# A change to a kernel

A Trainium2 kernel in Tile for eight cores. Each change is traced through the code before it is run; then its result is given, and at the end why.

## The inputs

From the reference program:

~~~python
D_MODEL = 1024
BATCH = 1
SEQ = 512
DEPTH = 2
CHUNK = 64
N_MIXERS = 2
EPS = 1e-6
A_HEADS = 16
A_HEAD_DIM = 64
A_KV_HEADS = 2
A_GROUP = A_HEADS // A_KV_HEADS
A_WINDOW = 128
A_WINDOW_CHUNKS = A_WINDOW // CHUNK
ROPE_THETA = 500000.0
ROPE_DIM = A_HEAD_DIM // 4
A_Q_COLS = A_HEADS * A_HEAD_DIM
A_KV_COLS = A_KV_HEADS * A_HEAD_DIM
A_IN_COLS = A_Q_COLS + 2 * A_KV_COLS
R_HEADS = 4
R_QK_DIM = D_MODEL // R_HEADS
R_V_DIM = 2 * D_MODEL // R_HEADS
R_ROT_BASE = 10000.0
R_QK_COLS = R_HEADS * R_QK_DIM
R_V_COLS = R_HEADS * R_V_DIM
R_IN_COLS = 2 * R_QK_COLS + 2 * R_V_COLS
D_FF = 2816
CONV_WIDTH = 3
N_A_LAYERS = (DEPTH + 1) // 2
N_B_LAYERS = DEPTH // 2
kernel_name = "hybrid_swa_sink_retention_convffn"
_drawn_inputs = setup_float32
def setup_float32(seed: int = 0) -> dict:
    key = jax.random.key(0)
    ks = jax.random.split(key, 14)
    f32 = jnp.float32
    def w(k, shape, fan_in):
        return jax.random.normal(k, shape, f32) * (fan_in ** -0.5)
    return {
        "x": jax.random.normal(ks[0], (BATCH, SEQ, D_MODEL), f32),
        "norm1_g": 1.0 + 0.02 * jax.random.normal(ks[1], (DEPTH, D_MODEL), f32),
        "norm2_g": 1.0 + 0.02 * jax.random.normal(ks[2], (DEPTH, D_MODEL), f32),
        "attn_w_qkv": w(ks[3], (N_A_LAYERS, D_MODEL, A_IN_COLS), D_MODEL),
        "attn_w_o": w(ks[4], (N_A_LAYERS, A_Q_COLS, D_MODEL), A_Q_COLS),
        "attn_q_gain": 1.0 + 0.02 * jax.random.normal(ks[5], (N_A_LAYERS, A_HEAD_DIM), f32),
        "attn_k_gain": 1.0 + 0.02 * jax.random.normal(ks[6], (N_A_LAYERS, A_HEAD_DIM), f32),
        "attn_sinks": 0.5 * jax.random.normal(ks[7], (N_A_LAYERS, A_HEADS), f32),
        "ret_w_in": w(ks[8], (N_B_LAYERS, D_MODEL, R_IN_COLS), D_MODEL),
        "ret_w_o": w(ks[9], (N_B_LAYERS, R_V_COLS, D_MODEL), R_V_COLS),
        "ffn_w_up": w(ks[10], (DEPTH, D_MODEL, 2 * D_FF), D_MODEL),
        "ffn_conv_w": w(ks[11], (DEPTH, CONV_WIDTH, 1, 2 * D_FF), CONV_WIDTH),
        "ffn_conv_b": 0.01 * jax.random.normal(ks[12], (DEPTH, 2 * D_FF), f32),
        "ffn_w_down": w(ks[13], (DEPTH, D_FF, D_MODEL), D_FF),
    }
def setup_float32(seed=0):
    import zlib
    import numpy as np
    out = dict(_drawn_inputs(seed))
    spreads = {}
    factors = {'attn_q_gain': 8.0,
     'attn_k_gain': 8.0,
     'attn_sinks': 8.0,
     'ffn_conv_b': 4.667,
     'norm2_g': 2.923}
    for name, (base, spread) in spreads.items():
        noise = np.random.default_rng([zlib.crc32(name.encode()), seed]).standard_normal(out[name].shape)
        drawn = base * np.exp(spread * noise) if base else spread * noise
        out[name] = __import__('jax').numpy.asarray(drawn.astype(out[name].dtype))
    for name, factor in factors.items():
        out[name] = (out[name] * factor).astype(out[name].dtype)
    return out
def setup_inputs():
    return {k: jnp.asarray(v).astype(jnp.bfloat16) for k, v in setup_float32(0).items()}
~~~

## The kernel

This version passes the check below.

~~~python
import math
import numpy as np
import concourse.bass as bass
from concourse import mybir
BF = mybir.dt.bfloat16
F32 = mybir.dt.float32
F16 = mybir.dt.float16
ALU = mybir.AluOpType
AF = mybir.ActivationFunctionType
AX = mybir.AxisListType
P = 128
T = 512
D = 1024
NH = 2
TH = T // NH
KT = D // P
EPS = 1e-6
C = 8
FF = 2816
FS = FF // C
MP = [128, 128, 96]
SL = [8, 8, 6]
ALL = ("core_a", "core_b", "hbm")
def input_shard_spec():
    return {
        "attn_w_o": (None, None, ALL),
        "ret_w_o": (None, None, ALL),
        "ffn_w_down": (None, None, ALL),
    }
def _host_tables():
    import ml_dtypes
    f = np.float32
    bf = ml_dtypes.bfloat16
    pos = np.arange(T, dtype=f)
    inv = np.power(f(500000.0), -np.arange(8, dtype=f) * f(2.0) / f(16.0)).astype(f)
    ang = pos[:, None] * inv[None, :]
    ca, sa = np.cos(ang).astype(f), np.sin(ang).astype(f)
    arot = np.concatenate([ca, ca, -sa, sa], axis=1)
    arot = arot.reshape(4, P, 32).transpose(1, 0, 2).reshape(P, 128)
    inv = np.power(f(10000.0), -np.arange(128, dtype=f) * f(2.0) / f(256.0)).astype(f)
    ang = inv[:, None] * pos[None, :]
    rc, rs = np.cos(ang), np.sin(ang)
    ident = np.eye(P, dtype=f)
    pairs = np.zeros((P, 4), f)
    for r in range(C):
        pairs[r, r // 2] = 1
    cb = np.concatenate([ident, np.ones((P, P), f), pairs], axis=1).astype(bf)
    rr = np.concatenate([rc, rs], axis=1).astype(bf)
    lg = np.log1p(-np.power(f(2.0), f(-5.0) - np.arange(4, dtype=f))).astype(f)
    s = np.arange(P)[:, None]
    t = np.arange(T)[None, :]
    ok = (s // 64) <= (t // 64)
    dec = np.where(ok[None], np.exp(lg[:, None, None] * np.abs(t - s)[None].astype(f)), 0.0) / 16.0
    cb = np.concatenate([np.ascontiguousarray(cb).view(f), arot.astype(f)], axis=1)
    return cb, rr, dec.astype(f)
def kernel(tc, ins, outs):
    nc = tc.nc
    out = outs[0]
    x = ins["x"]
    cb_np, rr_np, dec_np = _host_tables()
    cb_d = nc.inline_tensor(cb_np, name="cb_tab")
    rr_d = nc.inline_tensor(rr_np, name="rr_tab")
    dec_d = nc.inline_tensor(dec_np, name="dec_tab")
    sp, ac = nc.sync, nc.scalar
    V, A, PE, G = nc.vector, nc.scalar, nc.tensor, nc.gpsimd
    pid_s = sp.partition_id()
    pid_a = ac.partition_id()
    pid_p = PE.partition_id()
    from contextlib import ExitStack
    es = ExitStack()
    with es:
        ET = mybir.EngineType
        es.enter_context(tc.manual_schedule(engines={ET.PE, ET.DVE, ET.Activation, ET.Pool}))
        cp = es.enter_context(tc.sbuf_pool(name="cp", bufs=1))
        wk = es.enter_context(tc.sbuf_pool(name="wk", bufs=2))
        early_cm = tc.sbuf_pool(name="early", bufs=1)
        ea = early_cm.__enter__()
        pm = es.enter_context(tc.psum_pool(name="pm", bufs=5))
        pst = es.enter_context(tc.psum_pool(name="pst", bufs=2))
        pw = es.enter_context(tc.psum_pool(name="pw", bufs=1))
        def ct(name, shape, dt=BF, tag=None):
            return cp.tile(shape, dt, name=name, tag=tag or name)
        def et(name, shape, dt=BF, bufs=2):
            return ea.tile(shape, dt, name=name, tag=name, bufs=bufs)
        def mm(o, l, r, st, sp_):
            PE.matmul(o, l, r, start=st, stop=sp_)
        wz = ct("wz", [P, 512])
        V.memset(wz[:], 0.0)
        wps = pw.tile([P, 512], F32, name="warm")
        def warm(n, w=512):
            ps = wps
            for _ in range(n):
                mm(ps[:, 0:w], wz[:, 0:P], wz[:, 0:w], True, True)
        xt = [et(f"xt{i}", [P, D], bufs=1) for i in range(4)]
        wq = et("wq", [P, KT, 256], bufs=1)
        wo = ct("wo", [P, KT, P])
        cbf = ct("cb", [P, 258], F32)
        cb = cbf[:, 0:130].bitcast(BF)
        rr = ct("rr", [P, 2, T])
        dec = ct("dec", [P, T], F32)
        xown = ct("xown", [P, 4, P])
        wup = [[ct(f"wup0{ab}", [P, KT, FS]) for ab in range(2)], None]
        wdn = [ct("wdn0", [P, 22, P]), None]
        wri = {n: ct(f"wri{n}", [P, KT, 256]) for n in (0, 2, 3)}
        wro = ct("wro", [P, 16, P])
        grow = ct("grow", [10, P])
        grow2 = ct("grow2", [3, P])
        crow = ct("crow", [16, FS])
        gcol = ct("gcol", [P, 2], F32)
        grot = ct("grot", [P, 2, 32], F32)
        arg = ct("arg", [P, 4, 2, 32], F32)
        sk = ct("sk", [P, 2])
        ident = cb[:, 0:128]
        ones = cb[:, 128:256]
        pairs = cb[0:8, 256:260]
        arot = cbf[:, 130:258].rearrange("p (t c) -> p t c", c=32)
        sp.dma_start(out=cbf[:], in_=cb_d[:, :])
        sp.dma_start(out=grow[0:8, :], in_=ins["norm1_g"][0, :].rearrange("(k c) -> k c", c=P))
        sp.dma_start(out=xt[0][:], in_=x[0, 0:P, :])
        wqd = ins["attn_w_qkv"]
        kv_a = pid_a // 4
        ac.dma_start(out=wq[:, :, 0:128], in_=wqd[0, :, bass.ds(pid_a * 128, 128)].rearrange("(k p) c -> p k c", p=P))
        ac.dma_start(out=wq[:, :, 128:192], in_=wqd[0, :, bass.ds(kv_a * 64 + 1024, 64)].rearrange("(k p) c -> p k c", p=P))
        sp.dma_start(out=wq[:, :, 192:256], in_=wqd[0, :, bass.ds((pid_s // 4) * 64 + 1152, 64)].rearrange("(k p) c -> p k c", p=P))
        sp.dma_start(out=xt[1][:], in_=x[0, P:2 * P, :])
        sp.dma_start(out=xt[2][:], in_=x[0, 2 * P:3 * P, :])
        for a, nm_ in enumerate(("attn_q_gain", "attn_k_gain")):
            sp.dma_start(out=grow[8 + a:9 + a, :].rearrange("o (e d) -> o e d", e=2),
                         in_=ins[nm_][0:1, :].unsqueeze(1).broadcast_to([1, 2, 64]))
        sp.dma_start(out=xt[3][:], in_=x[0, 3 * P:4 * P, :])
        sp.dma_start(out=sk[:], in_=ins["attn_sinks"][0:1, bass.ds(pid_s * 2, 2)].broadcast_to([P, 2]))
        for ab in range(2):
            c_ = bass.ds(pid_s * FS + ab * FF, FS)
            sp.dma_start(out=crow[ab * 6:ab * 6 + 6, :], in_=ins["ffn_conv_w"][:, :, 0, c_].rearrange("l t c -> (l t) c"))
            sp.dma_start(out=crow[12 + ab * 2:14 + ab * 2, :], in_=ins["ffn_conv_b"][:, c_])
        sp.dma_start(out=grow2[0:2, :], in_=ins["norm2_g"][0:2, bass.ds(pid_s * 128, 128)])
        sp.dma_start(out=grow2[2:3, :], in_=ins["norm1_g"][1:2, bass.ds(pid_s * 128, 128)])
        sp.dma_start(out=wo[:], in_=ins["attn_w_o"][0].rearrange("(p k) c -> p k c", p=P))
        sp.dma_start(out=xown[:], in_=x[0, :, bass.ds(pid_s * 128, 128)].rearrange("(t p) c -> p t c", p=P))
        def load_up(l):
            for ab in range(2):
                sp.dma_start(out=wup[l][ab][:],
                             in_=ins["ffn_w_up"][l, :, bass.ds(pid_s * FS + ab * FF, FS)].rearrange("(k p) c -> p k c", p=P))
        def load_up1(ab, src):
            gate(wup[1][ab][0:1, 0, 0:1], src)
            sp.dma_start(out=wup[1][ab][:], in_=ins["ffn_w_up"][1, :, bass.ds(pid_s * FS + ab * FF, FS)].rearrange("(k p) c -> p k c", p=P))
        def load_down(l):
            src = ins["ffn_w_down"][l].rearrange("(r q) c -> r q c", r=C)
            for j in range(3):
                sp.dma_start(out=wdn[l][:, 8 * j:8 * j + SL[j], :],
                             in_=src[:, j * P:j * P + MP[j], :].rearrange("r (p a) c -> r p a c", p=16))
        wrd = ins["ret_w_in"]
        hd_s = pid_s // 2
        def gate(dst, src):
            G.tensor_copy(dst, src)
        def load_ri(n, src=None):
            if src is not None:
                gate(wri[n][0:1, 0, 0:1], src)
            off = {0: hd_s * 256 + (pid_s % 2) * 1024, 2: pid_s * 256 + 2048, 3: pid_s * 256 + 4096}[n]
            sp.dma_start(out=wri[n][:], in_=wrd[0, :, bass.ds(off, 256)].rearrange("(k p) c -> p k c", p=P))
        def load_rd(src):
            gate(rr[0:1, 0, 0:1], src)
            gate(dec[0:1, 0:1], src)
            sp.dma_start(out=rr[:], in_=rr_d[:, :].rearrange("p (a t) -> p a t", a=2))
            sp.dma_start(out=dec[:], in_=dec_d[bass.ds(hd_s, 1), :, :].rearrange("o p t -> (o p) t"))
        def load_ro(src):
            gate(wro[0:1, 0, 0:1], src)
            sp.dma_start(out=wro[:], in_=ins["ret_w_o"][0].rearrange("(k p) c -> p k c", p=P))
        load_up(0)
        load_ri(0)
        load_ri(3)
        warm(11)
        tg = pm.tile([P, 16], BF, name="mm")
        PE.transpose(tg[:, 0:8], grow[0:8, :], ident[0:8, 0:8])
        gc1 = ct("gc1", [P, 8], F32)
        V.tensor_copy(gc1[:], tg[:, 0:8])
        nsk = ct("nsk", [P, 2], F32)
        skf = ct("skf", [P, 2], F32)
        mhalf = ct("mhalf", [P, 3], F32)
        V.memset(mhalf[:], -0.5)
        mexp = ct("mexp", [P, 2, 2], F32)
        V.memset(mexp[:, 0, :], -0.5)
        V.memset(mexp[:, 1, :], -1.0)
        mexp8 = ct("mexp8", [P, 8], F32)
        V.memset(mexp8[:], -0.5)
        epsD = ct("epsD", [P, 2], F32)
        V.memset(epsD[:, 0:1], D * EPS)
        V.memset(epsD[:, 1:2], 512 * EPS)
        dga = ct("dga", [P, 3, P])
        dg = [ct("dg0", [P, 3, 3, P]), None]
        wqs = et("wqs", [P, KT, 256], F16, bufs=1)
        id16 = ct("id16", [P, P], F16)
        go = ct("go", [P, NH, KT, TH])
        gx = [ct("gx0", [P, NH, C, TH]), ct("gx1", [P, NH, C, TH]), None]
        gst = [ct(f"gst{i}", [C, NH, TH]) for i in range(4)]
        gh = [ct("gh0", [P, NH, 22, TH], tag="gh"), None]
        gqk = [ct("gqk0", [P, C, 2, TH]), None]
        hp = (pid_p // 2) * 2
        late = {}
        groups = [list(range(8))]
        cc = None
        sems = []
        def open_cc(shared, n):
            nonlocal cc
            cm = tc.collective(replica_groups=groups, shared_outs=shared, sems=n)
            cc = cm.__enter__()
            sems[:] = list(cc.sems)
            return cm
        cm1 = open_cc([go[:], gx[0][:], gx[1][:], gst[0][:], gst[1][:], gh[0][:], gqk[0][:]], 17)
        def send(dst, src, pat, **kw):
            s = sems.pop(0)
            inc = cc.remote_dma_broadcast_einops(dst, src, remote_sem=s, repeat=pat, **kw)
            return s, inc, dst
        def recv(tok):
            s, inc, dst = tok
            cc.wait_inc(s, inc, acquire=[dst])
        xT = et("xT", [P, KT, T], bufs=1)
        qkT = et("qkT", [P, 2, T], F16, bufs=1)
        Vo = et("Vo", [P, 4, 64], bufs=1)
        Ve = et("Ve", [P, 5, 64], bufs=1)
        V.memset(Ve[:, 0, :], 0.0)
        x1 = ct("x1", [P, T], F32, tag="x1")
        x2 = ct("x2", [P, T], F32)
        x3b = ct("x3b", [P, T])
        u = [ct("u0", [P, 6, T + 2], tag="u"), None]
        V.memset(u[0][:, :, 0:2], 0.0)
        vr = ct("vr", [P, 4, 256])
        g32 = ct("g32", [P, 3], F32)
        cw = ct("cw", [P, 3, 16], F32)
        ss = et("ss", [P, 4], F32, 1)
        rsv = et("rsv", [P, 4], F32, 1)
        sqs = [et(f"sq{i}", [P, 3, 65], F32, 1) for i in range(4)]
        r3s = [et(f"r3{i}", [P, 3], F32, 1) for i in range(4)]
        qbs = [et("qb", [P, 2, 4, 64], F16) for _ in range(2)]
        pqs, trs = {}, {}
        def x_sq(tt):
            junk = et("junk", [P, D], BF, 1)
            A.activation(junk[:], xt[tt][:], AF.Square, accum_out=ss[:, tt:tt + 1])
        def x_tr(tt):
            tr = pm.tile([P, KT, P], BF, name="mm")
            for k in range(KT):
                PE.transpose(tr[:, k, :], xt[tt][:, k * P:(k + 1) * P], ident)
            trs[tt] = tr
        def x_ev(tt, eng):
            (A.copy if eng is A else V.tensor_copy)(xT[:, :, tt * P:(tt + 1) * P], trs[tt][:])
        def x_st(tt):
            G.tensor_scalar(sqs[tt][:, :, 64:65], ss[:, tt:tt + 1].unsqueeze(1).broadcast_to([P, 3, 1]), 64 * EPS / D, 64 * EPS * EPS, ALU.mult, ALU.add)
        def x_rs(tt):
            G.tensor_scalar(rsv[:, tt:tt + 1], ss[:, tt:tt + 1], 1.0 / D, EPS, ALU.mult, ALU.add)
            G.tensor_tensor(rsv[:, tt:tt + 1], rsv[:, tt:tt + 1], mhalf[:, 0:1], ALU.pow)
        def at_qkv(tt):
            pq = pm.tile([P, 256], F32, name="mm")
            for k in range(KT):
                mm(pq[:], xT[:, k, tt * P:(tt + 1) * P], wqs[:, k, :], k == 0, k == KT - 1)
            pqs[tt] = pq
        def n_sq(tt):
            A.activation(sqs[tt][:, :, 0:64], pqs[tt][:, 0:192].rearrange("p (a d) -> p a d", d=64), AF.Square)
        def n_v(tt):
            A.mul(Vo[:, tt, :], pqs[tt][:, 192:256], rsv[:, tt:tt + 1])
        def n_ve(tt):
            G.tensor_copy(Ve[0:64, tt, :], Vo[0:64, tt, :])
            G.tensor_copy(Ve[64:128, tt + 1, :], Vo[64:128, tt, :])
        def n_red(tt):
            V.tensor_reduce(r3s[tt][:], sqs[tt][:], AX.X, ALU.add)
            G.tensor_tensor(r3s[tt][:], r3s[tt][:], mhalf[:], ALU.pow)
        rts = {}
        def n_qb(tt):
            h, i = tt // 2, tt % 2
            pq, qb, r3 = pqs[tt], qbs[h], r3s[tt]
            V.tensor_tensor(qb[:, i, 0:2, :], pq[:, 0:128].rearrange("p (a d) -> p a d", d=64),
                            r3[:, 0:2].unsqueeze(2).broadcast_to([P, 2, 64]), ALU.mult)
            V.tensor_scalar(qb[:, i, 2:4, :], pq[:, 128:192].unsqueeze(1).broadcast_to([P, 2, 64]), r3[:, 2:3], None, ALU.mult)
        def n_t(tt):
            h, i = tt // 2, tt % 2
            qb = qbs[h]
            t1 = et("t1", [P, 4, 16], F32)
            t2 = et("t2", [P, 4, 16], F32)
            q4 = qb[:, i, :, :].rearrange("p (a e) d -> p a e d", e=2)
            ar = lambda c, n: arg[:, tt, :, c:c + n].unsqueeze(2).broadcast_to([P, 2, 2, n])
            v4 = lambda t, c, n: t[:, :, c:c + n].rearrange("p (a e) d -> p a e d", e=2)
            V.tensor_tensor(v4(t1, 0, 16), q4[:, :, :, 0:16], ar(0, 16), ALU.mult)
            V.tensor_tensor(v4(t2, 0, 8), q4[:, :, :, 8:16], ar(16, 8), ALU.mult)
            V.tensor_tensor(v4(t2, 8, 8), q4[:, :, :, 0:8], ar(24, 8), ALU.mult)
            rts[tt] = (t1, t2)
        def n_add(tt):
            t1, t2 = rts[tt]
            V.tensor_tensor(qbs[tt // 2][:, tt % 2, :, 0:16], t1[:], t2[:], ALU.add)
        def s_tr(h):
            qb = qbs[h]
            trs2 = [pm.tile([P, 2, P], F16, name="mm") for _ in range(2)]
            for i in range(2):
                for a in range(2):
                    PE.transpose(trs2[a][:, i, :], qb[:, i, 2 * a:2 * a + 2, :].rearrange("p a d -> p (a d)"), id16[:])
            sl = slice(h * TH, (h + 1) * TH)
            V.tensor_scalar(qkT[:, 1, sl], trs2[1][:].rearrange("p i t -> p (i t)"), gcol[:, 1:2], None, ALU.mult)
            A.activation(qkT[:, 0, sl], trs2[0][:].rearrange("p i t -> p (i t)"), AF.Copy, scale=gcol[:, 0:1])
        sst = [dict(mx=et("mx", [P, 2, 2], F32), nm=et("nm", [P, 2, 2], F32), sm=et("sm", [P, 2, 2], F32),
                    ex=et("ex", [P, 2, 2], F32), p=et("p", [P, 2, 2, P], BF), sc=[]) for _ in range(2)]
        def s_al(h):
            for hd in range(2):
                s_ = pm.tile([P, 2, P], F32, name="mm")
                sst[h]["sc"].append(s_)
                if h == 0:
                    V.memset(s_[0:64, 0, 64:128], -1e30)
        def s_mm(h):
            for hd in range(2):
                s_ = sst[h]["sc"][hd]
                q0, k0 = qkT[hd * 64:hd * 64 + 64, 0, :], qkT[hd * 64:hd * 64 + 64, 1, :]
                for i in range(2):
                    t0 = (2 * h + i) * P
                    mm(s_[64:128, i, :], q0[:, t0 + 64:t0 + 128], k0[:, t0:t0 + 128], True, True)
                    mm(s_[0:64, i, 0:64], q0[:, t0:t0 + 64], k0[:, t0:t0 + 64], True, True)
                    if t0:
                        mm(s_[0:64, i, 64:128], q0[:, t0:t0 + 64], k0[:, t0 - 64:t0], True, True)
        def s_max(h, *hds):
            t = sst[h]
            for hd in hds or range(2):
                V.tensor_reduce(t["mx"][:, hd, :], t["sc"][hd][:], AX.X, ALU.max)
                V.tensor_scalar(t["nm"][:, hd, :], t["mx"][:, hd, :], -8.0, nsk[:, hd:hd + 1], ALU.mult, ALU.min)
        def s_exp(h, hd):
            t = sst[h]
            for i in range(2):
                A.activation(t["p"][:, hd, i, :], t["sc"][hd][:, i, :], AF.Exp, bias=t["nm"][:, hd, i:i + 1], scale=8.0,
                             accum_out=t["sm"][:, hd, i:i + 1])
            A.activation(t["ex"][:, hd, :], t["nm"][:, hd, :], AF.Exp, bias=skf[:, hd:hd + 1])
        def s_nrm(h):
            t = sst[h]
            V.tensor_tensor(t["sm"][:], t["sm"][:], t["ex"][:], ALU.add)
        def s_ri(h):
            t = sst[h]
            t["ri"] = et("ri", [P, 2, 2], BF)
            with nc.allow_low_precision("softmax weights are bf16"):
                V.reciprocal(t["ri"][:], t["sm"][:])
        def s_spr(h):
            t = sst[h]
            R = pst.tile([P, 2, P], F32, name="st")
            for hd in range(2):
                for i in range(2):
                    mm(R[hd * 64:hd * 64 + 64, i, :], t["ri"][:, hd, i:i + 1].broadcast_to([P, 64]), ident, True, True)
            t["R"] = et("R", [P, 2, P], F32)
            A.copy(t["R"][:], R[:])
        def o_tr(h, hd):
            p_ = sst[h]["p"]
            if hd == 0:
                sst[h]["pT"] = et("pT", [P, 2, 2, P], BF)
            tr = pm.tile([P, 2, P], BF, name="mm")
            for i in range(2):
                PE.transpose(tr[:, i, :], p_[:, hd, i, :], ident)
            V.tensor_copy(sst[h]["pT"][:, hd, :, :], tr[:])
        def o_pv(h):
            pT = sst[h]["pT"]
            po = pm.tile([P, 2, P], F32, name="mm")
            for hd in range(2):
                o = po[hd * 64:hd * 64 + 64, :, :]
                for i in range(2):
                    tt = 2 * h + i
                    mm(o[:, i, 64:128], Vo[:, tt, :], pT[:, hd, i, 64:128], True, True)
                    mm(o[:, i, 0:64], Ve[:, tt, :], pT[:, hd, i, 0:64], True, True)
            sst[h]["po"] = po
        def o_send(h):
            oT = sst[h]["oT"] = wk.tile([P, TH], BF, name="oT")
            V.tensor_tensor(oT[:], sst[h]["po"][:].rearrange("p i t -> p (i t)"), sst[h]["R"][:].rearrange("p i t -> p (i t)"), ALU.mult)
            return send(go[:, h, :, :], oT[:], "R (p a) f -> S (R p) a f", sizes={"p": 16})
        xg_t = {}
        def out_mm(h, tok):
            ps = pm.tile([P, TH], F32, name="mm")
            for i in range(2):
                tt = 2 * h + i
                mm(ps[:, i * P:(i + 1) * P], xown[:, tt, :], ident, i == 0, False)
            recv(tok)
            for k in range(KT):
                mm(ps[:], wo[:, k, :], go[:, h, k, :], False, k == KT - 1)
            return ps
        def xu_pay(h, ps, xprev, xn, gi, cp_=True):
            sl = slice(h * TH, (h + 1) * TH)
            pay = wk.tile([P, TH], BF, name="pay")
            sq = wk.tile([P, TH], BF, name="sqx")
            if xprev is None:
                V.tensor_scalar(pay[:], ps[:], g32[:, gi:gi + 1], None, ALU.mult)
                A.activation(sq[:], ps[:], AF.Square)
                if cp_:
                    V.tensor_copy(xn[:, sl], ps[:])
            else:
                V.scalar_tensor_tensor(pay[:], ps[:], g32[:, gi:gi + 1], xg_t[h][:], ALU.mult, ALU.add)
                V.tensor_tensor(xn[:, sl], ps[:], xprev[:, sl], ALU.add)
                A.activation(sq[:], xn[:, sl], AF.Square)
            return send(gx[gi][:, h, :, :], pay[:], "R p f -> S p R f"), sq
        def xu_st(h, xn, sq, sti, gnext=None):
            sl = slice(h * TH, (h + 1) * TH)
            st = pst.tile([P, TH], F32, name="st")
            mm(st[0:1, :], ones[:, 0:1], sq[:], True, True)
            pay2 = wk.tile([1, TH], BF, name="pay2")
            A.copy(pay2[:], st[0:1, :])
            tok = send(gst[sti][:, h, :], pay2[:], "R p f -> S (R p) f")
            if gnext is not None:
                xg_t[h] = wk.tile([P, TH], F32, name="xg")
                A.mul(xg_t[h][:], xn[:, sl], g32[:, gnext:gnext + 1])
            return tok, pay2
        def rs_a(h, tok, sti, sq=False):
            if tok is not None:
                recv(tok)
            st = pst.tile([P, 2], F32, name="st")
            for i in range(2):
                mm(st[:, i:i + 1], gst[sti][:, h, i * P:(i + 1) * P], ones[0:8, 0:1], True, True)
            n = 2 if sq else 1
            xe = wk.tile([P, 2], F32, name="xe")
            A.activation(xe[:], st[:], AF.Identity, bias=epsD[:, 0:1])
            rb = wk.tile([P, n, 2], BF, name=f"rb{n}")
            G.tensor_tensor(rb[:], xe[:].unsqueeze(1).broadcast_to([P, n, 2]), mexp[:, 0:n, :], ALU.pow)
            return rb
        def rs_x(h, tok, sti):
            recv(tok)
            st = pst.tile([P, 2], F32, name="st")
            for i in range(2):
                mm(st[:, i:i + 1], gst[sti][:, h, i * P:(i + 1) * P], ones[0:8, 0:1], True, True)
            xe = wk.tile([P, 2], F32, name="xe")
            A.activation(xe[:], st[:], AF.Identity, bias=epsD[:, 0:1])
            return xe
        def rs_p(xe, e):
            e.rb = wk.tile([P, 1, 2], BF, name="rb1")
            G.tensor_tensor(e.rb[:], xe[:].unsqueeze(1), mexp[:, 0:1, :], ALU.pow)
            e.rf = wk.tile([P, 2], F32, name="rf")
            return e.rb
        def rs_b(rb, n):
            bc = pst.tile([P, n, TH], F32, name="st")
            for a in range(n):
                for i in range(2):
                    mm(bc[:, a, i * P:(i + 1) * P], rb[:, a, i:i + 1].broadcast_to([P, P]), ident, True, True)
            r = wk.tile([P, n, TH], F32, name=f"rstd{n}")
            A.copy(r[:], bc[:])
            return r
        class Up:
            def __init__(self, l, h, gi, fast=(), nota=()):
                self.l, self.h, self.gi, self.fast, self.nota = l, h, gi, fast, nota
                self.b, self.cb, self.ta, self.tb, self.ga, self.toks = {}, {}, {}, {}, {}, []
                self.o = 2 + h * TH
                self.up = lambda j: u[l][0:MP[j], 2 * j:2 * j + 2, :]
                self.c = lambda j, ab, tap: ccol(l, j, ab, tap)
            def mm(self, j, ab, ks=range(KT)):
                if 0 not in ks:
                    dst = self.b[j][0:MP[j], ab, :]
                elif j in self.fast:
                    self.b[j, ab] = pm.tile([P, TH], F32, name="mm")
                    dst = self.b[j, ab][0:MP[j], :]
                else:
                    if ab == 0:
                        self.b[j] = pm.tile([P, 2, TH], F32, name="mm")
                    dst = self.b[j][0:MP[j], ab, :]
                for k in ks:
                    mm(dst, wup[self.l][ab][:, k, j * P:j * P + MP[j]], gx[self.gi][:, self.h, k, :], k == 0, k == KT - 1)
            def ev1(self, j, ab):
                o, mp = self.o, MP[j]
                V.tensor_tensor(self.up(j)[:, ab, o:o + TH], self.b[j, ab][0:mp, :], self.r[0:mp, 0, :], ALU.mult)
            def ev(self, j):
                o, mp = self.o, MP[j]
                V.tensor_tensor(self.up(j)[:, :, o:o + TH], self.b[j][0:mp, :, :], self.r[0:mp, 0, :].unsqueeze(1).broadcast_to([mp, 2, TH]), ALU.mult)
                if j in self.nota:
                    return
                self.ta[j] = wk.tile([P, TH], F32, name="cva")
                A.mul(self.ta[j][0:mp, :], self.up(j)[:, 0, o:o + TH], self.c(j, 0, 2))
            def ta1(self, j):
                self.ta[j] = wk.tile([P, TH], F32, name="cva")
                A.mul(self.ta[j][0:MP[j], :], self.up(j)[:, 0, self.o:self.o + TH], self.c(j, 0, 2))
            def conv(self, j, ab, dgt):
                mp, o = MP[j], self.o
                ps = pm.tile([P, TH], F32, name="mm")
                for tap in range(3):
                    mm(ps[0:mp, :], dgt[0:mp, tap, 0:mp], self.up(j)[:, ab, o - 2 + tap:o - 2 + tap + TH], tap == 0, tap == 2)
                return ps
            def cbm(self, j):
                self.cb[j] = self.conv(j, 1, dg[self.l][:, j, :, :])
            def bb_a(self, j):
                mp, o = MP[j], self.o
                ub_ = self.up(j)[:, 1, :]
                tb = self.tb[j] = wk.tile([P, TH], F32, name="cvb")
                A.activation(tb[0:mp, :], ub_[:, o:o + TH], AF.Identity, scale=self.c(j, 1, 2), bias=self.c(j, 1, 3))
                t2 = self.t2 = wk.tile([P, 2, TH], F32, name="cvb2")
                for tap in range(2):
                    A.mul(t2[0:mp, tap, :], ub_[:, o - 2 + tap:o - 2 + tap + TH], self.c(j, 1, tap))
            def bb_p(self, j):
                mp, t2, tb = MP[j], self.t2, self.tb[j]
                G.tensor_tensor(t2[0:mp, 0, :], t2[0:mp, 0, :], t2[0:mp, 1, :], ALU.add)
                G.tensor_tensor(tb[0:mp, :], tb[0:mp, :], t2[0:mp, 0, :], ALU.add)
            def cam(self, j):
                self.ta[j] = self.conv(j, 0, dga)
            def gelu(self, j):
                mp = MP[j]
                self.ga[j] = wk.tile([P, TH], BF, name="ga")
                A.activation(self.ga[j][0:mp, :], self.ta[j][0:mp, :], AF.Gelu, bias=self.c(j, 0, 3))
            def tap_a(self, j):
                mp, o, ta = MP[j], self.o, self.ta[j]
                V.scalar_tensor_tensor(ta[0:mp, :], self.up(j)[:, 0, o - 1:o - 1 + TH], self.c(j, 0, 1), ta[0:mp, :], ALU.mult, ALU.add)
            def tap_b(self, j):
                mp, o, ta = MP[j], self.o, self.ta[j]
                V.scalar_tensor_tensor(ta[0:mp, :], self.up(j)[:, 0, o - 2:o - 2 + TH], self.c(j, 0, 0), ta[0:mp, :], ALU.mult, ALU.add)
                self.gelu(j)
            def tap(self, j):
                self.tap_a(j)
                self.tap_b(j)
            def prod(self, j):
                mp = MP[j]
                hb = wk.tile([P, TH], BF, name=f"hb{j}")
                if j in self.tb:
                    V.tensor_tensor(hb[0:mp, :], self.tb[j][0:mp, :], self.ga[j][0:mp, :], ALU.mult)
                else:
                    V.scalar_tensor_tensor(hb[0:mp, :], self.cb[j][0:mp, :], self.c(j, 1, 3), self.ga[j][0:mp, :], ALU.add, ALU.mult)
                self.toks.append(send(gh[self.l][:, self.h, 8 * j:8 * j + SL[j], :], hb[0:mp, :], "R (p a) f -> S (R p) a f", sizes={"p": 16}))
        def ccol(l, j, ab, tap):
            c_ = 12 + ab * 2 + l if tap == 3 else ab * 6 + l * 3 + tap
            return cw[0:MP[j], j, c_:c_ + 1]
        def make_diag(l, js):
            for j in js:
                for tap in range(3):
                    V.tensor_scalar(dg[l][0:MP[j], j, tap, :], ident[0:MP[j], :], ccol(l, j, 1, tap), None, ALU.mult)
        def ffn_up(l, toks, gi, sti, hooks, fast=()):
            hk = lambda n: hooks.get(n, lambda: None)()
            ua, ub = Up(l, 0, gi, (), (2,) if True else ()), Up(l, 1, gi, fast, (2,) if True else ())
            recv(toks[0][0])
            ua.mm(0, 0)
            rb = rs_a(0, toks[0][1], sti)
            ua.mm(0, 1)
            hk("m01")
            if True:
                ua.r = rs_b(rb, 1)
                ua.ev(0)
            ua.mm(1, 0)
            if False:
                ua.r = rs_b(rb, 1)
                ua.ev(0)
            hk("m10")
            ua.mm(1, 1)
            hk("rst")
            ua.bb_a(0)
            ua.bb_p(0)
            ua.tap(0)
            hk("banks")
            ua.ev(1)
            ua.mm(2, 0)
            hk("scale")
            ua.tap_a(1)
            hk("pay")
            ua.mm(2, 1)
            if False:
                ua.cbm(1)
            hk("st")
            if True:
                rb = rs_a(1, toks[1][1], sti)
                ua.bb_a(1)
            ua.prod(0)
            if True:
                ua.bb_p(1)
            ua.tap_b(1)
            ua.ev(2)
            if False:
                ua.prod(1)
            recv(toks[1][0])
            if False:
                ua.cbm(2)
            ub.mm(0, 0)
            if False:
                rb = rs_a(1, toks[1][1], sti)
            else:
                ub.mm(0, 1)
            if True:
                ub.r = rs_b(rb, 1)
                ua.bb_a(2)
                ub.ev(0)
                ua.prod(1)
                ua.bb_p(2)
                ub.mm(1, 0)
                ub.mm(1, 1)
                ub.cbm(0)
                ua.cam(2)
                ub.tap(0)
                ua.gelu(2)
                ub.ev(1)
                ub.prod(0)
                ua.prod(2)
                ub.mm(2, 0)
                ub.tap(1)
            else:
                ua.tap(2)
                ub.mm(0, 1)
                ub.r = rs_b(rb, 1)
                ub.ev(0)
                ua.prod(2)
                ub.bb_a(0)
                ub.bb_p(0)
                ub.mm(1, 0)
                ub.mm(1, 1)
                ub.tap(0)
                ub.ev(1)
                ub.mm(2, 0)
            return ua, ub
        def ffn_up1(toks, hooks):
            ua, ub = Up(1, 0, 2, (), (2,)), Up(1, 1, 2, (), (2,))
            recv(toks[0][0])
            ua.mm(0, 0, range(0, 4))
            rb = rs_a(0, toks[0][1], 3)
            ua.mm(0, 0, range(4, 8))
            ua.mm(0, 1, range(0, 5))
            ua.r = rs_b(rb, 1)
            ua.mm(0, 1, range(5, 8))
            ua.ev(0)
            hooks["m01"]()
            ua.mm(1, 0)
            ua.bb_a(0)
            ua.tap_a(0)
            ua.mm(1, 1)
            hooks["rst"]()
            ua.bb_p(0)
            ua.tap_b(0)
            ua.ev(1)
            ua.mm(2, 0)
            ua.tap_a(1)
            ua.prod(0)
            ua.bb_a(1)
            ua.mm(2, 1)
            recv(toks[1][0])
            ub.mm(0, 0, range(0, 4))
            rb = rs_a(1, toks[1][1], 3)
            ub.mm(0, 0, range(4, 8))
            ua.bb_p(1)
            ua.tap_b(1)
            ua.ev(2)
            ub.mm(0, 1)
            ub.r = rs_b(rb, 1)
            ua.bb_a(2)
            ua.cam(2)
            ub.ev(0)
            ua.prod(1)
            ua.bb_p(2)
            ua.gelu(2)
            ub.mm(1, 0)
            ub.mm(1, 1)
            ub.cbm(0)
            ub.tap(0)
            ub.ev(1)
            ub.prod(0)
            ua.prod(2)
            ub.mm(2, 0)
            ub.tap(1)
            return ua, ub
        def down_mm(l, h, ps, j, tok):
            recv(tok)
            for k in range(8 * j, 8 * j + SL[j]):
                mm(ps[:], wdn[l][:, k, :], gh[l][:, h, k, :], k == 0, k == 21)
        class Ret:
            def __init__(self, h):
                self.h = h
                self.sl = slice(h * TH, (h + 1) * TH)
                self.b = {}
            def proj(self, n, ms=(0, 1), ks=range(KT)):
                h = self.h
                if 0 in ms and 0 in ks:
                    self.b[n] = pm.tile([P, 2, TH], F32, name="mm")
                for m in ms:
                    for k in ks:
                        if n == 2:
                            mm(self.b[n][:, m, :], gx[1][:, h, k, m * P:(m + 1) * P], wri[2][:, k, :], k == 0, k == KT - 1)
                        else:
                            mm(self.b[n][:, m, :], wri[n][:, k, m * P:(m + 1) * P], gx[1][:, h, k, :], k == 0, k == KT - 1)
            def rot(self):
                sl, h = self.sl, self.h
                raw = lt("rawqk", [P, 2, TH], BF)
                V.tensor_tensor(raw[:], self.b[0][:], self.r[:, 0, :].unsqueeze(1).broadcast_to([P, 2, TH]), ALU.mult)
                co, si = rr[:, 0, sl], rr[:, 1, sl]
                pay = lt("payx", [P, 2, TH], BF)
                ta = lt("rta", [P, 2, TH], BF)
                tb = lt("rtb", [P, 2, TH], BF)
                V.tensor_tensor(ta[:], raw[:], co.unsqueeze(1).broadcast_to([P, 2, TH]), ALU.mult)
                V.tensor_tensor(tb[:], raw[:], si.unsqueeze(1).broadcast_to([P, 2, TH]), ALU.mult)
                V.tensor_tensor(pay[:, 0, :], ta[:, 0, :], tb[:, 1, :], ALU.subtract)
                V.tensor_tensor(pay[:, 1, :], ta[:, 1, :], tb[:, 0, :], ALU.add)
                self.pay = pay
            def xsend(self):
                self.tx = send(gqk[self.h][:], self.pay[:], "R p m f -> S p R m f")
            def vev(self):
                G.tensor_copy(self.rf[:], self.rb[:, 0, :])
                for m in range(2):
                    A.mul(vr[:, 2 * self.h + m, :], self.b[2][:, m, :], self.rf[:, m:m + 1])
            def gev(self):
                self.gs = lt("gs", [P, 2, TH], F32)
                self.th = lt("th", [P, 2, TH], F32, bufs=1)
                V.tensor_tensor(self.gs[:], self.b[3][:], self.r[:, 0, :].unsqueeze(1).broadcast_to([P, 2, TH]), ALU.mult)
                A.activation(self.th[:], self.gs[:], AF.Tanh, scale=0.5)
            def gate(self):
                V.scalar_tensor_tensor(self.gs[:], self.th[:], 1.0, self.gs[:], ALU.add, ALU.mult)
            def score(self):
                h = self.h
                self.nj = 2 * (h + 1)
                self.sds = []
                for j0 in range(0, self.nj, 2):
                    ps = pm.tile([P, 2, TH], F32, name="mm")
                    los = [max(0, j * P - h * TH) for j in (j0, j0 + 1)]
                    for e in range(2):
                        j, n = j0 + e, TH - los[e]
                        for m in range(2):
                            kt = gqk[j // 2][:, bass.ds(hp + 1, 1), m, (j % 2) * P:(j % 2 + 1) * P].rearrange("p o t -> p (o t)")
                            qt = gqk[h][:, bass.ds(hp, 1), m, los[e]:TH].rearrange("p o t -> p (o t)")
                            mm(ps[:, e, 0:n], kt, qt, m == 0, m == 1)
                    for e in range(2):
                        j, lo, n = j0 + e, los[e], TH - los[e]
                        d0 = h * TH + lo - j * P
                        sd = lt(f"sd{j}", [P, TH], BF)
                        V.tensor_tensor(sd[:, 0:n], ps[:, e, 0:n], dec[:, d0:d0 + n], ALU.mult)
                        self.sds.append((sd, lo, n))
            def pv(self):
                h = self.h
                pay = lt("payr", [P, 2, TH], BF)
                self.sq = lt("sqo", [P, 2, TH], BF)
                bk = [pm.tile([P, TH], F32, name="mm") for _ in range(2)]
                for j in range(self.nj):
                    sd, lo, n = self.sds[j]
                    for m in range(2):
                        mm(bk[m][:, lo:TH], vr[:, j, m * P:(m + 1) * P], sd[:, 0:n], j == 0, j == self.nj - 1)
                for m in range(2):
                    V.scalar_tensor_tensor(pay[:, m, :], self.gs[:, m, :], 0.5 * math.sqrt(512.0), bk[m][:], ALU.mult, ALU.mult)
                    A.activation(self.sq[:, m, :], bk[m][:], AF.Square)
                self.tg = send(late["gr"][:, h, :, :, :], pay[:], "R p m f -> S p R m f")
            def stat(self, keep=None):
                st = pst.tile([P, TH], F32, name="st")
                for m in range(2):
                    mm(st[0:1, :], ones[:, 0:1], self.sq[:, m, :], m == 0, m == 1)
                pay2 = wk.tile([1, TH], BF, name="pay2")
                A.copy(pay2[:], st[0:1, :])
                if keep is not None:
                    keep.append(pay2)
                self.ts = send(gst[2][:, self.h, :], pay2[:], "R p f -> S (R p) f")
            def out_st(self):
                h = self.h
                recv(self.ts)
                st = pst.tile([P, 2, 4], F32, name="st")
                for i in range(2):
                    mm(st[:, i, :], gst[2][:, h, i * P:(i + 1) * P], pairs, True, True)
                xe = wk.tile([P, 8], F32, name="xe8")
                A.activation(xe[:], st[:].rearrange("p i a -> p (i a)"), AF.Identity, bias=epsD[:, 1:2])
                self.rt = wk.tile([P, 8], F32, name="rt8")
                G.tensor_tensor(self.rt[:], xe[:], mexp8[:], ALU.pow)
            def out_b(self, i):
                h = self.h
                if i == 0:
                    recv(self.tg)
                    self.banks = []
                bank = pm.tile([P, 4, P], F32, name="mm")
                self.banks.append(bank)
                for a in range(4):
                    for k in range(4):
                        kk = 4 * a + k
                        mm(bank[:, a, :], late["gr"][:, h, kk // 2, kk % 2, i * P:(i + 1) * P], wro[:, kk, :], k == 0, k == 3)
            def out_s(self):
                self.rs = []
                for i in range(2):
                    sc = lt(f"rsc{i}", [P, 4, P], BF)
                    V.tensor_tensor(sc[:], self.banks[i][:], self.rt[:, 4 * i:4 * i + 4].unsqueeze(2).broadcast_to([P, 4, P]), ALU.mult)
                    self.rs.append(sc)
            def out_a(self):
                ps = pm.tile([P, TH], F32, name="mm")
                for i in range(2):
                    for a in range(4):
                        mm(ps[:, i * P:(i + 1) * P], self.rs[i][:, a, :], ident, a == 0, a == 3)
                return ps
        def fin_mm(h, pss, j, toks, iis=(0, 1)):
            if iis[0] == 0:
                recv(toks[j])
            for i in iis:
                for k in range(8 * j, 8 * j + SL[j]):
                    mm(pss[i][:], gh[1][:, h, k, i * P:(i + 1) * P], wdn[1][:, k, :], False, k == 21)
        def fin_res(h):
            pss = [pm.tile([P, P], F32, name="mm") for _ in range(2)]
            for i in range(2):
                tt = 2 * h + i
                mm(pss[i][:], x3b[:, tt * P:(tt + 1) * P], ident, True, False)
            return pss
        def fin_out(h, pss, iis=(0, 1)):
            for i in iis:
                tt = 2 * h + i
                fo = wk.tile([P, P], BF, name=f"fo{h}")
                V.tensor_copy(fo[:], pss[i][:])
                ftok[tt] = send(late["gf"][:, tt, :, :], fo[:], "R p f -> S p R f")
        ftok = {}
        def fin_st(tts):
            for tt in tts:
                recv(ftok[tt])
                if tt == 1:
                    gate(late["gf"][0:1, tt, 0, 0:1], late["gf"][0:1, tt, 0, 0:1])
                sp.dma_start(out=out[0, tt * P:(tt + 1) * P, :], in_=late["gf"][:, tt, :, :].rearrange("p r f -> p (r f)"))
        H2 = range(NH)
        V.tensor_copy(id16[:], ident)
        x_sq(0)
        x_tr(0)
        x_ev(0, V)
        x_sq(1)
        x_tr(1)
        x_ev(1, V)
        x_st(0)
        x_st(1)
        for k in range(KT):
            eng = (V, V, V, V, V, A, A, G)[k]
            if eng is A:
                A.mul(wqs[:, k, :], wq[:, k, :], gc1[:, k:k + 1])
            else:
                eng.tensor_scalar(wqs[:, k, :], wq[:, k, :], gc1[:, k:k + 1], None, ALU.mult)
        G.tensor_scalar(nsk[:], sk[:], -1.0, None, ALU.mult)
        G.tensor_copy(skf[:], sk[:])
        at_qkv(0)
        gt_ = pst.tile([P, 2, 16], F32, name="st")
        for a_ in range(2):
            mm(gt_[:, a_, :], ident[0:10, 8 + a_:9 + a_].broadcast_to([10, P]), grow[:, 0:16], True, True)
        at_qkv(1)
        x_sq(2)
        x_st(2)
        n_sq(0)
        for c_, d_, n_ in ((0, 0, 16), (16, 8, 8), (24, 0, 8)):
            V.tensor_copy(grot[:, :, c_:c_ + n_], gt_[:, :, d_:d_ + n_])
        G.tensor_tensor(arg[:], arot.unsqueeze(2).broadcast_to([P, 4, 2, 32]), grot[:].unsqueeze(1).broadcast_to([P, 4, 2, 32]), ALU.mult)
        n_red(0)
        x_sq(3)
        n_sq(1)
        n_red(1)
        x_tr(2)
        x_ev(2, A)
        x_st(3)
        tg = pst.tile([P, 16], BF, name="st")
        PE.transpose(tg[:, 0:10], grow[0:10, :], ident[0:10, 0:10])
        x_tr(3)
        V.tensor_copy(gcol[:], tg[:, 8:10])
        n_qb(0)
        V.memset(gcol[0:16, :], 1.0)
        V.memset(gcol[64:80, :], 1.0)
        at_qkv(2)
        x_ev(3, A)
        x_rs(0)
        x_rs(1)
        n_t(0)
        n_qb(1)
        n_add(0)
        n_t(1)
        n_sq(2)
        n_add(1)
        n_red(2)
        s_tr(0)
        n_v(0)
        n_v(1)
        s_al(0)
        s_mm(0)
        at_qkv(3)
        n_ve(0)
        n_ve(1)
        s_max(0, 0)
        s_exp(0, 0)
        n_sq(3)
        s_max(0, 1)
        s_exp(0, 1)
        x_rs(2)
        x_rs(3)
        n_qb(2)
        o_tr(0, 0)
        n_red(3)
        n_t(2)
        n_add(2)
        s_nrm(0)
        o_tr(0, 1)
        s_ri(0)
        s_spr(0)
        o_pv(0)
        n_qb(3)
        n_v(2)
        n_v(3)
        a = [None, None]
        a[0] = o_send(0)
        n_t(3)
        n_add(3)
        s_tr(1)
        s_al(1)
        s_mm(1)
        n_ve(2)
        n_ve(3)
        for j in range(3):
            gate(wdn[0][0:1, 8 * j, 0:1], sst[0]["oT"][0:1, 0:1])
        load_down(0)
        s_max(1)
        s_exp(1, 0)
        s_exp(1, 1)
        tg = pst.tile([P, 4], BF, name="st")
        PE.transpose(tg[:, 0:3], grow2[:], ident[0:3, 0:3])
        tg2 = pst.tile([P, 3, 16], BF, name="st")
        for j in range(3):
            PE.transpose(tg2[0:MP[j], j, :], crow[:, j * P:j * P + MP[j]], ident[0:16, 0:16])
        V.tensor_scalar(g32[:, 0:1], tg[:, 0:1], 32.0, None, ALU.mult)
        V.tensor_scalar(g32[:, 1:2], tg[:, 2:3], 32.0, None, ALU.mult)
        V.tensor_scalar(g32[:, 2:3], tg[:, 1:2], 32.0, None, ALU.mult)
        V.tensor_copy(cw[:, 0:2, :], tg2[:, 0:2, :])
        V.tensor_copy(cw[0:96, 2, :], tg2[0:96, 2, :])
        b = [[None, None], [None, None]]
        ps = out_mm(0, a[0])
        b[0][0], sq = xu_pay(0, ps, None, x1, 0, False)
        o_tr(1, 0)
        o_tr(1, 1)
        s_nrm(1)
        s_ri(1)
        warm(3, 256)
        s_spr(1)
        o_pv(1)
        b[0][1], p2 = xu_st(0, x1, sq, 0)
        A.activation(skf[0:1, 0:1], mhalf[0:1, 0:1], AF.Gelu)
        a[1] = o_send(1)
        warm(4, 256)
        V.tensor_copy(x1[:, 0:TH], ps[:])
        xg_t[0] = wk.tile([P, TH], F32, name="xg")
        A.mul(xg_t[0][:], x1[:, 0:TH], g32[:, 1:2])
        early_cm.__exit__(None, None, None)
        la = es.enter_context(tc.sbuf_pool(name="late", bufs=1))
        def lt(name, shape, dt=BF, bufs=2):
            return la.tile(shape, dt, name=name, tag=name, bufs=bufs)
        wup[1] = [lt(f"wup1{ab}", [P, KT, FS], bufs=1) for ab in range(2)]
        wdn[1] = lt("wdn1", [P, 22, P], bufs=1)
        make_diag(0, [0, 1])
        load_ri(2, p2[0:1, 0:1])
        load_up1(0, p2[0:1, 0:1])
        def h_m01():
            ps = out_mm(1, a[1])
            b[1][0], h_m01.sq = xu_pay(1, ps, None, x1, 0)
        def h_m10():
            b[1][1], p2 = xu_st(1, x1, h_m01.sq, 0, 1)
            make_diag(0, [2])
            for tap in range(3):
                V.tensor_scalar(dga[0:96, tap, :], ident[0:96, :], ccol(0, 2, 0, tap), None, ALU.mult)
            load_ro(p2[0:1, 0:1])
            load_rd(p2[0:1, 0:1])
        ua, ub = ffn_up(0, b, 0, 0, {"m01": h_m01, "m10": h_m10})
        ub.mm(2, 1)
        ub.cbm(1)
        ub.ev(2)
        ub.prod(1)
        psa = pm.tile([P, TH], F32, name="mm")
        down_mm(0, 0, psa, 0, ua.toks[0])
        ub.cam(2)
        ub.gelu(2)
        ub.cbm(2)
        ub.prod(2)
        down_mm(0, 0, psa, 1, ua.toks[1])
        down_mm(0, 0, psa, 2, ua.toks[2])
        d = [[None, None], [None, None]]
        d[0][0], sq = xu_pay(0, psa, x1, x2, 1)
        psb = pm.tile([P, TH], F32, name="mm")
        down_mm(0, 1, psb, 0, ub.toks[0])
        down_mm(0, 1, psb, 1, ub.toks[1])
        d[0][1], p2 = xu_st(0, x2, sq, 1, 2)
        down_mm(0, 1, psb, 2, ub.toks[2])
        e0, e1 = Ret(0), Ret(1)
        recv(d[0][0])
        e0.proj(0, (0,), range(0, 4))
        xe = rs_x(0, d[0][1], 1)
        e0.proj(0, (0,), range(4, 8))
        d[1][0], sq = xu_pay(1, psb, x1, x2, 1)
        rs_p(xe, e0)
        e0.proj(0, (1,), range(0, 6))
        e0.r = rs_b(e0.rb, 1)
        e0.proj(0, (1,), range(6, 8))
        d[1][1], p2 = xu_st(1, x2, sq, 1, 2)
        e0.proj(3, (0,))
        e0.rot()
        recv(d[1][0])
        e1.proj(0, (0,))
        e0.xsend()
        rs_p(rs_x(1, d[1][1], 1), e1)
        e1.proj(0, (1,))
        e1.r = rs_b(e1.rb, 1)
        e0.proj(3, (1,))
        e1.rot()
        e0.gev()
        e0.proj(2)
        e0.vev()
        recv(e0.tx)
        cm1.__exit__(None, None, None)
        late["gr"] = ct("gr", [P, NH, C, 2, TH])
        late["gf"] = ct("gf", [P, 4, C, P], tag="go")
        gx[2] = ct("gx2", [P, NH, C, TH], tag="gx0")
        gh[1] = ct("gh1", [P, NH, 22, TH], tag="gh")
        gqk[1] = ct("gqk1", [P, C, 2, TH])
        late["x3"] = ct("x3", [P, T], F32, tag="x1")
        u[1] = ct("u1", [P, 6, T + 2], tag="u")
        cm2 = open_cc([late["gr"][:], late["gf"][:], gx[2][:], gst[2][:], gst[3][:], gh[1][:], gqk[1][:]], 19)
        es.callback(lambda: cm2.__exit__(None, None, None))
        e1.xsend()
        G.memset(u[1][:, :, 0:2], 0.0)
        e0.score()
        e0.gate()
        e1.proj(3, (0,))
        e0.pv()
        e1.proj(3, (1,))
        e0.stat(src := [])
        load_up1(1, src[0][0:1, 0:1])
        e1.gev()
        recv(e1.tx)
        e1.score()
        e1.proj(2)
        e1.vev()
        e0.out_st()
        e1.gate()
        e1.pv()
        e0.out_b(0)
        e0.out_b(1)
        e1.stat()
        e0.out_s()
        ps = e0.out_a()
        g = [[None, None], [None, None]]
        g[0][0], sq = xu_pay(0, ps, x2, late["x3"], 2)
        e1.out_st()
        e1.out_b(0)
        g[0][1], p2 = xu_st(0, late["x3"], sq, 3)
        dg[1] = ct("dg1", [P, 3, 3, P], tag="dg0")
        make_diag(1, [0, 1, 2])
        for tap in range(3):
            V.tensor_scalar(dga[0:96, tap, :], ident[0:96, :], ccol(1, 2, 0, tap), None, ALU.mult)
        for j in range(3):
            gate(wdn[1][0:1, 8 * j, 0:1], p2[0:1, 0:1])
        load_down(1)
        A.copy(x3b[:, 0:TH], late["x3"][:, 0:TH])
        e1.out_b(1)
        e1.out_s()
        def h_pay():
            ps = e1.out_a()
            g[1][0], h_pay.sq = xu_pay(1, ps, x2, late["x3"], 2)
        def h_st():
            g[1][1], _ = xu_st(1, late["x3"], h_pay.sq, 3)
        ua, ub = ffn_up1(g, {"m01": h_pay, "rst": h_st})
        ub.mm(2, 1)
        ub.cbm(1)
        ub.ev(2)
        ub.prod(1)
        A.copy(x3b[:, TH:T], late["x3"][:, TH:T])
        pa = fin_res(0)
        fin_mm(0, pa, 0, ua.toks)
        ub.cam(2)
        ub.gelu(2)
        ub.cbm(2)
        ub.prod(2)
        fin_mm(0, pa, 1, ua.toks)
        fin_mm(0, pa, 2, ua.toks, (0,))
        fin_out(0, pa, (0,))
        fin_mm(0, pa, 2, ua.toks, (1,))
        fin_out(0, pa, (1,))
        fin_st((0,))
        pb = fin_res(1)
        for j in range(3):
            fin_mm(1, pb, j, ub.toks)
        fin_out(1, pb)
        fin_st((1, 2, 3))
~~~

## The check

Each version is built for the chip and then run in the instruction-level simulator with its race detector on. The run must end, and the outputs must be finite and agree with the reference within bounds. A version can fail by a data race, a semaphore race, a deadlock, NaN or inf, wrong values, a read of memory that it has not written, or a refusal by the build. The simulator fills memory that was never written with NaN and refuses most reads of bytes that still belong to an earlier tile. Tile gives a tile its slot at its first write; tiles of one tag take their slots in the order in which the code first writes them, while other ready work may be reordered; a deadlock over slots is found when the kernel is built. The race detector takes semaphore waits and drains, with what follows from them, as order. Queue order serves between TensorE's matmuls and transposes, except in the row-tile case below; on another engine it does not order a compute instruction's write after an earlier compute instruction's read, whatever the distance. It also counts as data races, when nothing orders them, two engines on one PSUM bank and 32-partition quadrant, reads included; two matmuls from different row tiles of one tiling mode into one bank and quadrant; and two Pool instructions in which different Q7 cores both read or both write the same 16 partitions, the cores being counted from each operand's start partition. A wait on an engine's compute instruction covers its earlier compute instructions. Most reads of SBUF or PSUM bytes last written under another tensor's name are refused, padding included.

## Change 1, to the kernel above

~~~diff
--- before.py
+++ after.py
@@ -790,17 +790,19 @@
         x_sq(0)
         x_tr(0)
         x_ev(0, V)
-        x_sq(1)
-        x_tr(1)
-        x_ev(1, V)
-        x_st(0)
-        x_st(1)
         for k in range(KT):
             eng = (V, V, V, V, V, A, A, G)[k]
             if eng is A:
                 A.mul(wqs[:, k, :], wq[:, k, :], gc1[:, k:k + 1])
             else:
                 eng.tensor_scalar(wqs[:, k, :], wq[:, k, :], gc1[:, k:k + 1], None, ALU.mult)
+        x_sq(1)
+        x_tr(1)
+        x_ev(1, V)
+        x_st(0)
+        x_rs(0)
+        x_st(1)
+        x_rs(1)
         G.tensor_scalar(nsk[:], sk[:], -1.0, None, ALU.mult)
         G.tensor_copy(skf[:], sk[:])
         at_qkv(0)
@@ -808,19 +810,19 @@
         for a_ in range(2):
             mm(gt_[:, a_, :], ident[0:10, 8 + a_:9 + a_].broadcast_to([10, P]), grow[:, 0:16], True, True)
         at_qkv(1)
-        x_sq(2)
-        x_st(2)
         n_sq(0)
+        n_red(0)
         for c_, d_, n_ in ((0, 0, 16), (16, 8, 8), (24, 0, 8)):
             V.tensor_copy(grot[:, :, c_:c_ + n_], gt_[:, :, d_:d_ + n_])
-        G.tensor_tensor(arg[:], arot.unsqueeze(2).broadcast_to([P, 4, 2, 32]), grot[:].unsqueeze(1).broadcast_to([P, 4, 2, 32]), ALU.mult)
-        n_red(0)
-        x_sq(3)
+        V.tensor_tensor(arg[:], arot.unsqueeze(2).broadcast_to([P, 4, 2, 32]), grot[:].unsqueeze(1).broadcast_to([P, 4, 2, 32]), ALU.mult)
+        x_sq(2)
         n_sq(1)
         n_red(1)
+        n_v(0)
+        n_v(1)
         x_tr(2)
         x_ev(2, A)
-        x_st(3)
+        x_st(2)
         tg = pst.tile([P, 16], BF, name="st")
         PE.transpose(tg[:, 0:10], grow[0:10, :], ident[0:10, 0:10])
         x_tr(3)
@@ -830,25 +832,23 @@
         V.memset(gcol[64:80, :], 1.0)
         at_qkv(2)
         x_ev(3, A)
-        x_rs(0)
-        x_rs(1)
         n_t(0)
         n_qb(1)
         n_add(0)
         n_t(1)
+        n_add(1)
+        s_al(0)
+        s_tr(0)
+        s_mm(0)
         n_sq(2)
-        n_add(1)
         n_red(2)
-        s_tr(0)
-        n_v(0)
-        n_v(1)
-        s_al(0)
-        s_mm(0)
+        x_sq(3)
         at_qkv(3)
         n_ve(0)
         n_ve(1)
         s_max(0, 0)
         s_exp(0, 0)
+        x_st(3)
         n_sq(3)
         s_max(0, 1)
         s_exp(0, 1)
~~~

### Trace

1. The diff, hunk by hunk.
 - Hunk 1: the `wqs` loop now precedes `x_sq(1)`, `x_tr(1)`, `x_ev(1, V)`. `x_rs(0)` and `x_rs(1)` are issued there too (`ss`, `rsv`, tag "mm").
 - Hunk 2: `x_sq(2)`, `x_st(2)`, `x_sq(3)`, `x_st(3)` move later; `n_red(0)` precedes the `grot` copies; `arg` is made by V instead of G; `n_v(0)` and `n_v(1)` move up (`pqs`, `Vo`).
 - Hunk 3: `s_al(0)` precedes `s_tr(0)`; `n_sq(2)`, `n_red(2)` follow `s_mm(0)`; `x_sq(3)` precedes `at_qkv(3)`; `x_st(3)` follows `s_exp(0, 0)` (tag "mm", `sqs`).

2. Hunk 1: does any reader now precede its writer? The loop reads `wq` and `gc1`; neither depends on `x_sq(1)`. `x_rs(0)` reads `ss[:, 0:1]` from `x_sq(0)` and `mhalf`, set at the top. `x_rs(1)` follows `x_sq(1)`. `at_qkv(0)` needs every `wqs[:, k, :]` and `xT` columns 0–127; `at_qkv(1)` needs columns 128–255 from `x_ev(1, V)`. All are issued earlier.

3. Statistics columns. `n_red(tt)` reduces all 65 columns of `sqs[tt]`, so column 64 needs `x_st(tt)` first. For 0 and 1 it is in hunk 1. For 2, `x_sq(2)` comes before `n_sq(1)`, `x_st(2)` after `x_ev(2, A)`, and `n_red(2)` after `s_mm(0)`. For 3, `x_sq(3)` precedes `at_qkv(3)`, `x_st(3)` follows `s_exp(0, 0)`, and `n_red(3)` comes after `o_tr(0, 0)`. `x_rs(2)` and `x_rs(3)` still follow `s_exp(0, 1)`. No column is read as unwritten NaN; columns 0–63 come from `n_sq`, each still ahead of its reduction.

4. Is `V.tensor_tensor(arg[:], ...)` legal? Both inputs and the output are fp32 in SBUF and start at partition 0, so the Trainium skill's rule on two SBUF inputs in different quadrants is met. The shape is [128, 4, 2, 32]: three free dimensions, as in `n_t`, where V multiplies `q4[:, :, :, 0:16]` by a broadcast [128, 2, 2, 16]. `grot` is written by three V copies covering columns 0–15, 16–23 and 24–31, a full 32. The skill warns that the Vector drain does not protect a read after write, but Tile tracks this dependency and emits the wait. `n_t(0)` reads `arg` later.

5. Early `n_v`. `A.mul(Vo[:, tt, :], pqs[tt][:, 192:256], rsv[:, tt:tt + 1])` needs `at_qkv(tt)` and `x_rs(tt)`; both precede. V's `n_qb(0)` reads the same bank: could A and V collide there? Tile serializes two engines on one bank within a tensor, reads included. `n_ve` still reads `Vo` afterwards.

6. Slots of tag "mm", five banks. After `at_qkv(1)`: pq0 and pq1 live. `x_tr(2)` makes 3, and `x_ev(2, A)` frees one. `x_tr(3)` makes 3, `at_qkv(2)` makes 4. `n_qb(0)`, `n_qb(1)` with the early `n_v` free pq0 and pq1; `x_ev(3, A)` frees tr3. That leaves pq2. `s_al(0)` memsets both score tiles: 3. `s_tr(0)` adds two: exactly 5. Can this lock? Both transposes are read by V and A inside `s_tr(0)`, so they free before `at_qkv(3)` takes pq3: 4 live. `o_tr(0, 0)` needs a fifth, which is free even without counting the score tile released by `s_exp(0, 0)`. Every release needed is issued before the claim, so no cycle forms. A strictly rotating assignment would put pq3 on pq2's slot in the old order as well; slots come from a free pool.

7. Score banks. The memset touches only `s_[0:64, 0, 64:128]`; do matmuls on partitions 64–127 race the bank's earlier readers? The memset is the tile's first write and waits for the old tile's accessors. `s_mm(0)` reads `qkT[:, 1, :]`, which V writes after both memsets, so its wait covers them. The masked 64 columns keep -1e30: for t0 = 0 the third matmul is skipped, and a `start` matmul clears bits, not data, as the Trainium skill states. The two heads' row tiles write separate banks.

8. Pool neighbours. `x_st(3)` now follows `n_ve(1)`, whose second copy starts at partition 64. It reads `ss` and writes `sqs[3]`, sharing no bytes with `Vo` or `Ve`. The old successor `x_rs(2)` likewise spanned all partitions with other bytes. `x_rs` updates `rsv` in place from start partition 0 both times, so each core meets its own partitions.

9. Temporaries. `junk` has one buffer and only A writes it. `t1`/`t2` have two: `n_add(0)` and `n_add(1)` precede `n_t(2)`. Tag "st" holds `gt_` and `tg`, two slots, both drained by V before `s_spr(0)`. SBUF sizes are unchanged.

10. No fault was found. The riskiest new access is the claim of all five "mm" banks by `s_al(0)` followed by `s_tr(0)`; it closes because the two `qkT` evacuations free two of them before `at_qkv(3)`. The forecast is a pass.

Verdict before the run: it passes the check (chance of passing: 88 in 100).

### Result

The version passed the check.

## Why change 1 passed

A near version deadlocked:

~~~text
concourse.bass_interp.DeadlockException: Deadlock detected!
Tile mm_378 (needed by I-380, InstMatmult from kernel.py::293) is waiting for a slot of tag 'mm' (without tag= or offset=, a tile's tag is its name) of pool 'pm' (bufs=5); all of that tag's slots are held by mm_286, mm_298, mm_346, mm_374, mm_376.
If the tiles on a line above must be live at the same time, raise bufs= for their tag or give some of them another tag.
Core 0, ins I-381, InstMatmult from kernel.py::293 deadlocked waiting for instruction I-380, InstMatmult from kernel.py::293 to start in instruction I-381
[cut]
~~~

From that version to this one:

~~~diff
--- before.py
+++ after.py
@@ -801,5 +801,7 @@
         x_ev(1, V)
         x_st(0)
+        x_rs(0)
         x_st(1)
+        x_rs(1)
         G.tensor_scalar(nsk[:], sk[:], -1.0, None, ALU.mult)
         G.tensor_copy(skf[:], sk[:])
@@ -817,4 +819,6 @@
         n_sq(1)
         n_red(1)
+        n_v(0)
+        n_v(1)
         x_tr(2)
         x_ev(2, A)
@@ -829,6 +833,4 @@
         at_qkv(2)
         x_ev(3, A)
-        x_rs(0)
-        x_rs(1)
         n_t(0)
         n_qb(1)
@@ -840,6 +842,4 @@
         s_mm(0)
         n_sq(2)
-        n_v(0)
-        n_v(1)
         n_red(2)
         x_sq(3)
~~~

The tight place is tag `mm` of pool `pm`, `bufs=5`, around `s_tr(0)`. After `at_qkv(2)` and `x_ev(3, A)` the projections of tiles 0, 1 and 2 may be held. `s_al(0)` now comes before `s_tr(0)` and takes two score banks, and `s_tr(0)` needs two more: seven if tiles 0 and 1 are still live, five if both are released.

In the near version their last reader is `n_v`, through `pqs[tt][:, 192:256]`. In this version `n_v(0)` and `n_v(1)` precede `x_tr(2)`, and `n_qb` has also read both before `s_al(0)`. Moving `x_rs(0)` and `x_rs(1)` up supplies `rsv` for those calls.

The near version issued `n_v` after `n_sq(2)`. Its message shows `mm_378` waiting while `mm_286`, `mm_298`, `mm_346`, `mm_374`, `mm_376` hold all five slots: by the code's order, projections 0, 1, 2 and the two score tiles. The waiting line, `kernel.py::293`, is the `PE.transpose` of `s_tr`, so `mm_378` is the first tile of `s_tr(0)`. On ScalarE the `qkT[:, 0, sl]` activation came before `n_v`; it needed the transposes, which needed a slot that `n_v` would free.

The deciding rule, from the message and the code's order, is that a slot's release must not stand behind work waiting for it. In the original kernel `s_tr(0)` ran before `s_al(0)`, with `n_v` between: three projections plus two transposes fill exactly five.

On a chip. No chip run of this version is shown, and a pass in the simulator leaves that open.

The trace in hindsight. The forecast was right. Step 6 decided it: "with the early `n_v` free pq0 and pq1" names the releases that the near version lacked, and its counts of five, then four live banks, recount correctly.

Step 10 is false where the five-bank claim "closes because the two `qkT` evacuations free two of them before `at_qkv(3)`". Those evacuations run only after the claim succeeds; the early `n_v(0)` and `n_v(1)`, which together with `n_qb(0)` and `n_qb(1)` release projections 0 and 1, make it fit. The evacuations serve the later claim by `at_qkv(3)`.

The pass settles for the checker the doubts about `arg` on V, the `sqs` order and the Pool neighbours.

To carry over. When score tiles are claimed ahead of transposes in one fixed-size PSUM tag, list each held tile's last reader and, for each tile whose slot the new claim needs, confirm that it is issued before any instruction on its own engine that depends on the new claim. Move that reader's own inputs, here `rsv` from `x_rs`, along with it.
